# A change to a kernel

A Trainium2 kernel in raw Bass for eight cores. Each change is traced through the code before it is run; then its result is given, and at the end why.

## The inputs

From the reference program:

~~~python
D_MODEL = 1024
BATCH = 8
SEQ = 2048
DEPTH = 2
CTX_LEN = 256
GRID_W = 64
INNER = D_MODEL
HEAD_DIM = 64
A_WIDTH = INNER // 2
B_WIDTH = INNER - A_WIDTH
B_HEADS = B_WIDTH // HEAD_DIM
B_KV_HEADS = B_HEADS // 4
KV_WIDTH = B_KV_HEADS * HEAD_DIM
CONV_WIDTH = 31
Q_BLOCK = 128
ROPE_THETA = 10000.0
C_WIDTH = INNER // 2
C_GROUPS = 4
C_GROUP_DIM = C_WIDTH // C_GROUPS
D_WIDTH = INNER - C_WIDTH
D_HEADS = D_WIDTH // HEAD_DIM
NA_ROWS = 8
NA_COLS = 16
EPS = 1e-6
NEG_INF = -1e30
N_AB = (DEPTH + 1) // 2
N_CD = DEPTH // 2
AB_Q_OFF = 2 * A_WIDTH
AB_K_OFF = AB_Q_OFF + B_WIDTH
AB_V_OFF = AB_K_OFF + KV_WIDTH
AB_Z_OFF = AB_V_OFF + KV_WIDTH
AB_IN = AB_Z_OFF + INNER
CD_Q_OFF = C_WIDTH
CD_K_OFF = CD_Q_OFF + D_WIDTH
CD_V_OFF = CD_K_OFF + D_WIDTH
CD_Z_OFF = CD_V_OFF + D_WIDTH
CD_IN = CD_Z_OFF + INNER
def setup_inputs(seed: int = 0) -> dict:
    key = jax.random.key(seed)
    ks = iter(jax.random.split(key, 32))
    nrm = lambda shape, s: jax.random.normal(next(ks), shape, jnp.float32) * s
    gain = lambda shape: 1.0 + nrm(shape, 0.05)
    return {
        "x": nrm((BATCH, SEQ, D_MODEL), 1.0),
        "c": nrm((BATCH, D_MODEL), 1.0),
        "ctx": nrm((BATCH, CTX_LEN, D_MODEL), 1.0),
        "c_ctx": nrm((D_MODEL,), 1.0),
        "ab_w_ada": nrm((N_AB, D_MODEL, 3 * D_MODEL), 0.5 * D_MODEL ** -0.5),
        "ab_b_ada": nrm((N_AB, 3 * D_MODEL), 0.01),
        "ab_norm_g": gain((N_AB, D_MODEL)),
        "ab_w_in": nrm((N_AB, D_MODEL, AB_IN), D_MODEL ** -0.5),
        "ab_conv_w": nrm((N_AB, CONV_WIDTH, A_WIDTH), CONV_WIDTH ** -0.5),
        "ab_conv_b": nrm((N_AB, A_WIDTH), 0.01),
        "ab_ln_g": gain((N_AB, A_WIDTH)),
        "ab_ln_b": nrm((N_AB, A_WIDTH), 0.01),
        "ab_q_norm_g": gain((N_AB, HEAD_DIM)),
        "ab_k_norm_g": gain((N_AB, HEAD_DIM)),
        "ab_w_out": nrm((N_AB, INNER, D_MODEL), INNER ** -0.5),
        "cd_w_ada": nrm((N_CD, D_MODEL, 3 * D_MODEL), 0.5 * D_MODEL ** -0.5),
        "cd_b_ada": nrm((N_CD, 3 * D_MODEL), 0.01),
        "cd_norm_g": gain((N_CD, D_MODEL)),
        "cd_w_in": nrm((N_CD, D_MODEL, CD_IN), D_MODEL ** -0.5),
        "cd_w_fourier": nrm((N_CD, C_GROUPS, C_GROUP_DIM, C_GROUP_DIM), C_GROUP_DIM ** -0.5),
        "cd_rpb": nrm((N_CD, D_HEADS, 2 * NA_ROWS - 1, 2 * NA_COLS - 1), 0.1),
        "cd_w_out": nrm((N_CD, INNER, D_MODEL), INNER ** -0.5),
        "final_norm_g": gain((D_MODEL,)),
    }
~~~

## The kernel

This version passes the check below. Parts that the changes do not touch are left out, as marked.

~~~python
import numpy as np
from contextlib import ExitStack
import ml_dtypes
import concourse.bass as bass
import concourse.mybir as mybir
from concourse.bass_utils import run_bass_kernel_spmd
F32 = mybir.dt.float32
BF16 = mybir.dt.bfloat16
AF = mybir.ActivationFunctionType
ALU = mybir.AluOpType
AX = mybir.AxisListType
D = 1024
S = 2048
LC = 256
T = S + LC
NT = 18
NTL = 16
KC = 8
EPS = 1e-6
AB_IN = 2816
CD_IN = 3072
NEG = -30000.0
NPE = 15
BLOCKS = [(0, 512), (512, 512), (1024, 512), (1536, 512), (2048, 256)]
OB5 = [(0, 512), (512, 512), (1024, 512), (1536, 512), (2048, 271)]
KB = [(0, 4), (4, 4), (8, 4), (12, 4), (16, 2)]
class Arena:
# ... lines 28 to 33 left out
    def alloc(self, free_shape, dtype):
        n = int(np.prod(free_shape))
        sz = 4 if dtype == F32 else 2
        self.off = (self.off + 63) // 64 * 64
        nb = n * sz
        assert self.off + nb <= self.n, (self.off, nb, self.n)
        v = self.t[:, self.off // 2:(self.off + nb) // 2]
        self.off += nb
        if dtype == F32:
            v = v.bitcast(F32)
        if len(free_shape) == 2:
            v = v.rearrange("p (a b) -> p a b", a=free_shape[0])
        elif len(free_shape) == 3:
            v = v.rearrange("p (a b c) -> p a b c", a=free_shape[0], b=free_shape[1])
        return v
class Own:
    def __init__(self, sem):
        self.sem = sem
        self.n = 0
    def __call__(self, ins):
        ins.then_inc(self.sem, 1)
        self.n += 1
        return self.n
V_L = [dict(bada=16, g=40), dict(bada=60, g=84)]
V_CB, V_LNG, V_LNB = 48, 52, 56
# ... lines 59 to 100 stand in the diff
    def din(name, shape, dt=F32):
        return nc.dram_tensor(name, list(shape), dt, kind="ExternalInput").ap()
    def sb(name, shape, dt):
# ... lines 104 to 110 stand in the diff
    vecs = din("vecs", [NV, 128])
    ident_d = din("ident", [128, 128])
    rope_d = din("rope", [128, NT * 128])
    gqk_d = din("gqk", [2, 64])
    conv_w_d = din("conv_w", [31, 512])
    w_ada_d = [din("w_ada0", [D, 3072]), din("w_ada1", [D, 3072])]
    b_gate_d = [din("b_gate0", [D]), din("b_gate1", [D])]
    w_in_d = [din("w_in0", [D, AB_IN]), din("w_in1", [D, CD_IN])]
    w_out_d = [din("w_out0", [D, D]), din("w_out1", [D, D])]
    w_four_d = din("w_four", [4, 128, 128])
# ... lines 121 to 123 left out
    bm_d = din("bm", [128, 4, 2 * NP * 128])
    fg_d = din("final_g", [D])
    xs1 = nc.dram_tensor("xs1", [T, D], F32, kind="Internal").ap()
    out_d = nc.dram_tensor("out", [S, D], F32, kind="ExternalOutput").ap()
    HT = sb("HT", [128, KC, T], BF16)
    YT = sb("YT", [128, KC, T], BF16)
    W0 = sb("W0", [128, KC, 1024], BF16)
    W1 = sb("W1", [128, KC, 512], BF16)
# ... lines 132 to 134 left out
    MOD = sb("MOD", [128, 4, KC], F32)
    ident32 = sb("ident32", [128, 128], F32)
    identb = sb("identb", [128, 128], BF16)
# ... lines 138 to 145 left out
    SCB = sb("SCB", [128, KC, 2], BF16)
    CCSC = sb("CCSC", [128, 256], BF16)
    WC = sb("WC", [128, 4, 128], BF16)
    AR_BYTES = 88 * 1024
    ARt = sb("ARENA", [128, AR_BYTES // 2], BF16)
    AR = Arena(ARt, AR_BYTES)
    PSt = [stack.enter_context(nc.psum_tensor(f"PS{i}", [128, 1024], F32)) for i in range(4)]
    def bank(i):
        return PSt[i // 2][:, (i % 2) * 512:(i % 2 + 1) * 512]
    def bankb(i):
        return bank(i).bitcast(BF16)
    s_bar = sem("phase_ends")
    o_act, o_dve, o_pool = Own(sem("act_own")), Own(sem("dve_own")), Own(sem("pool_own"))
    d_w0, d_w1 = sem("w0_landed"), sem("w1_landed")
    W0_LOADS = ['ada0_0', 'ada0_2', 'ada0_4', 'conv', 'qkv', 'out0', 'ada1_0', 'ada1_2', 'ada1_4', 'four',
                'na_v', 'na1_q', 'na1_k', 'na1_z', 'na3_q', 'na3_k', 'na3_z', 'out1']
    W1_LOADS = ['ada0_1', 'ada0_3', 'ada0_5', 'convz', 'attnz', 'ada1_1', 'ada1_3', 'ada1_5', 'fourz',
                'na0_q', 'na0_k', 'na0_z', 'na2_q', 'na2_k', 'na2_z']
    w0_at = {n: 16 * (i + 1) for i, n in enumerate(W0_LOADS)}
    w1_at = {n: 16 * (i + 1) for i, n in enumerate(W1_LOADS)}
    phase_no = {}
    def phase_end(e, name):
        k = phase_no.get(name, 0) + 1
        phase_no[name] = k
        e.drain().then_inc(s_bar, 1)
        e.wait_ge(s_bar, 5 * k)
    def wload(pool, Wt, s, src, c0, n, d0=0):
        pool.dma_start(out=Wt[:, :, d0:d0 + n],
                       in_=src.rearrange("(k q) n -> q k n", q=128)[:, :, c0:c0 + n]).then_inc(s, 16)
    d_id, d_gqk, d_vl, d_cwl, d_c16 = sem("ident_landed"), sem("gqk_landed"), sem("vecs_landed"), sem("convw_landed"), sem("ccsc_wc_landed")
# ... lines 176 to 197 left out
    def dve_setup(dve):
        dve.memset(ONESM[:], 1.0 / 512.0).then_inc(su_dve, 1)
        dve.wait_ge(d_id, 16)
        dve.tensor_copy(identb[:], ident32[:]).then_inc(su_dve, 1)
# ... lines 202 to 208 left out
    def act_setup(act):
        act.wait_ge(su_dve, 3)
        act.activation(SC32[:], VT[:, 0:16], AF.Silu).then_inc(su_act, 1)
# ... lines 212 to 219 left out
    def pool_adaln(pool, l):
        for blk in range(6):
            if blk >= 2:
                pool.wait_ge(ad_pe, AD_N * l + blk - 1)
            Wt, s = (W0, d_w0) if blk % 2 == 0 else (W1, d_w1)
            wload(pool, Wt, s, w_ada_d[l], blk * 512, 512)
    def pe_adaln(pe, l):
        for blk in range(6):
            if blk % 2 == 0:
                Wt = W0
                pe.wait_ge(d_w0, w0_at[f'ada{l}_{blk}'])
            else:
                Wt = W1
                pe.wait_ge(d_w1, w1_at[f'ada{l}_{blk}'])
            if blk < 4:
                for jj in range(4):
                    j = blk * 4 + jj
                    for k in range(KC):
                        m = pe.matmul(bank(2)[:, j * 2:j * 2 + 2], Wt[:, k, jj * 128:(jj + 1) * 128], SCB[:, k, :],
                                      start=(k == 0), stop=(k == KC - 1))
                m.then_inc(ad_pe, 1)
            else:
                if blk == 4:
                    pe.wait_ge(ad_scr, l + 1)
                for wsel in range(2):
                    if blk == 5:
                        pe.wait_ge(ad_dve, 4 * l + wsel + 1)
                    for k in range(KC):
                        m = pe.matmul(bank(3 + wsel), SCR[:, wsel * 8 + k, :], Wt[:, k, 0:512],
                                      start=(k == 0), stop=(k == KC - 1))
                    m.then_inc(ad_pe, 1)
    def dve_adaln(dve, l):
        vb, vg = V_L[l]['bada'], V_L[l]['g']
        dve.tensor_copy(SCR, SC32[:, 0:16].unsqueeze(2).broadcast_to([128, 16, 128])).then_inc(ad_scr, 1)
        dve.wait_ge(d_bg, 16 * (l + 1))
        for half in range(2):
            for wsel in range(2):
                dve.wait_ge(ad_pe, AD_N * l + 4 + 2 * half + wsel + 1)
                sl = slice(half * 512, (half + 1) * 512)
                dve.tensor_tensor(GATE[:, wsel, sl], bank(3 + wsel), BG[:, sl], op=ALU.add).then_inc(ad_dve, 1)
        pm = bank(2)[:, 0:32].rearrange("p (j w) -> p j w", w=2)
        for wsel in range(2):
            o_dve(dve.tensor_tensor(MOD[:, 2 * wsel, :], pm[:, 0:8, wsel], VT[:, vb:vb + 8], op=ALU.add))
            k = o_dve(dve.tensor_tensor(MOD[:, 2 * wsel + 1, :], pm[:, 8:16, wsel], VT[:, vb + 8:vb + 16], op=ALU.add))
            dve.wait_ge(o_dve.sem, k)
            o_dve(dve.scalar_tensor_tensor(MOD[:, 2 * wsel + 1, :], MOD[:, 2 * wsel + 1, :], 1.0, VT[:, vg:vg + 8],
                                           op0=ALU.add, op1=ALU.mult))
# ... lines 267 to 273 left out
    for ph, n, m in (('norm0', NT, 2), ('out0', NT, 3), ('norm1', NT, 2), ('out1', NTL, 3)):
# ... lines 275 to 277 left out
    def xsrc(l, t):
        if l == 0:
            return x[t * 128:(t + 1) * 128, :] if t < NTL else ctx[(t - NTL) * 128:(t - NTL + 1) * 128, :]
# ... lines 281 to 287 left out
    def act_norm(act, l):
# ... lines 289 to 294 left out
        for t in range(NT):
# ... lines 296 to 299 left out
            for c in range(4):
                i = act.activation(HT[:, c, t * 128:(t + 1) * 128], bank((t % 2) * 2)[:, c * 128:(c + 1) * 128], AF.Identity,
                                   scale=MOD[:, 2 * wsel + 1, c:c + 1], bias=MOD[:, 2 * wsel, c:c + 1])
# ... lines 303 to 307 left out
    def dve_norm(dve, l):
        def scale_x(t):
            dve.wait_ge(nm_sq, NT * l + t + 1)
            dve.tensor_scalar(MSQ[:, t:t + 1], SS[:, t:t + 1], 1.0 / D, EPS, op0=ALU.mult, op1=ALU.add).then_inc(nm_msq, 1)
# ... lines 312 to 314 left out
            dve.tensor_scalar(XH[t % 2], XT[t % 2][:], RS[:, t:t + 1], None, op0=ALU.mult).then_inc(nm_xh, 1)
# ... lines 316 to 345 left out
    ND = 31 - NPE
    def pool_conv(pool):
# ... lines 348 to 352 left out
        for cc in range(4):
            if cc >= 2:
                pool.wait_ge(cv_tap, 5 * (cc - 1))
            pool.tensor_tensor(DGs[cc % 2], identb[:].unsqueeze(1).broadcast_to([128, NPE, 128]),
                               CW[:, cc, 0:NPE].unsqueeze(2).broadcast_to([128, NPE, 128]), op=ALU.mult).then_inc(cv_dg, 1)
            for bi, (b0, bn) in enumerate(BLOCKS):
# ... lines 359 to 365 left out
                pool.tensor_tensor(GLUs[cc % 2][:, pos:pos + bn], AVs[n % 2][:, 0:bn], SIGs[n % 2][:, 0:bn],
                                   op=ALU.mult).then_inc(cv_glu, 1)
# ... lines 368 to 370 left out
    def pe_conv(pe):
        n = 0
        for cc in range(4):
            for bi, (b0, bn) in enumerate(BLOCKS):
                if n == 0:
                    pe.wait_ge(d_w0, w0_at['conv'])
# ... lines 377 to 403 left out
    def act_conv(act):
        def castout(c):
            act.wait_ge(cv_dve, c + 1)
            act.activation(YT[:, c, 0:S], ACCs[c % 2][:, 0:S], AF.Copy)
            act.activation(YT[:, c, S:T], ACCs[c % 2][:, 2063:2319], AF.Copy).then_inc(cv_cast, 1)
# ... lines 409 to 469 left out
    AR.off = attn_mark
# ... lines 471 to 484 left out
    def nr_args(name):
        if name[0] == 'k':
            b = int(name[1:])
            t0, nt = KB[b]
# ... lines 489 to 495 left out
    def act_nr(act, name):
        t0, nt, hpt, src, dst, gsel, cq, sq = nr_args(name)
# ... lines 498 to 503 left out
    def pool_nr(pool, name):
        t0, nt, hpt, src, dst, gsel, cq, sq = nr_args(name)
# ... lines 506 to 508 left out
    def dve_nr(dve, name):
        t0, nt, hpt, src, dst, gsel, cq, sq = nr_args(name)
# ... lines 511 to 516 left out
        dve.tensor_scalar(SSQ[:, 0:nh], SSQ[:, 0:nh], 1.0 / 64, EPS, op0=ALU.mult, op1=ALU.add).then_inc(nr_ms, 1)
# ... lines 518 to 521 left out
        dve.tensor_tensor(qn4, src.rearrange("p t (h d) -> p t h d", h=hpt),
                          SSQ[:, 0:nh].rearrange("p (t h) -> p t h", t=nt).unsqueeze(3).broadcast_to([128, nt, hpt, 64]),
                          op=ALU.mult).then_inc(nr_rd, 1)
# ... lines 525 to 548 left out
        dve.tensor_tensor(dst[:, :, :, :, 1], ta, tb, op=ALU.add).then_inc(nr_done, 1)
# ... lines 550 to 556 left out
    def pe_kv(pe, b):
        t0, nt = KB[b]
# ... lines 559 to 566 left out
    def act_kv(act, b):
        t0, nt = KB[b]
# ... lines 569 to 578 left out
        act.activation(KRs[b % 2][:, 0:nt, :, 64:128], KRs[b % 2][:, 0:nt, :, 0:64], AF.Copy).then_inc(kv_dup, 1)
    def pe_kt(pe, b):
        t0, nt = KB[b]
# ... lines 582 to 591 left out
    def act_kt(act, b):
        t0, nt = KB[b]
        act.wait_ge(kb_pe, b + 1)
        act.activation(KT2[:, :, t0 * 128:(t0 + nt) * 128], bankb(7)[:, 0:2 * nt * 128].rearrange("p (h n) -> p h n", h=2),
                       AF.Copy).then_inc(kb_act, 1)
# ... lines 597 to 605 left out
    def dve_qt(dve, t, qs, bsel):
        qab = QABs[bsel]
        src3 = bankb(7)[:, 0:512].rearrange("p (a n) -> p a n", a=4)
        dve.wait_ge(pb_pe, t + 1)
        o_dve(dve.tensor_copy(qab[0:64, :, 0, qs * 128:(qs + 1) * 128], src3[0:64]))
        dve.tensor_copy(qab[64:128, :, 1, qs * 128:(qs + 1) * 128], src3[64:128]).then_inc(pb_dve, 1)
    def act_ln_stats(act, b):
        b0, bn = BLOCKS[b]
# ... lines 614 to 625 left out
        act.activation(MNs[b % 2][:, 0:bn], bank(0)[:, 0:bn], AF.Copy).then_inc(ln_mn, 1)
        act.wait_ge(ln_ve, b + 1)
        act.activation(VEs[b % 2][:, 0:bn], VEs[b % 2][:, 0:bn], AF.Sqrt).then_inc(ln_sd, 1)
    def pe_ln_stats(pe, b):
        b0, bn = BLOCKS[b]
# ... lines 631 to 641 left out
    def dve_ln_stats(dve, b):
        b0, bn = BLOCKS[b]
# ... lines 644 to 646 left out
        dve.scalar_tensor_tensor(VE[:, 0:bn], bank(1)[:, 0:bn], EPS, M2[:, 0:bn], op0=ALU.add, op1=ALU.subtract).then_inc(ln_ve, 1)
        dve.wait_ge(ln_sd, b + 1)
        dve.reciprocal(VE[:, 0:bn], VE[:, 0:bn]).then_inc(ln_rstd, 1)
    def pe_ln_z(pe, b):
        b0, bn = BLOCKS[b]
# ... lines 652 to 659 left out
    def act_ln_z(act, b):
        b0, bn = BLOCKS[b]
        for cc in range(4):
# ... lines 663 to 666 left out
            act.activation(SZs[b % 2][:, cc, 0:bn], bank(2 + u % 2)[:, 0:bn], AF.Silu).then_inc(lz_act, 1)
    def dve_ln_out(dve, b):
        b0, bn = BLOCKS[b]
        for cc in range(4):
# ... lines 671 to 679 left out
            dve.tensor_tensor(T1[:, 0:bn], T1[:, 0:bn], VEs[b % 2][:, 0:bn], op=ALU.mult).then_inc(lp_t, 1)
            dve.wait_ge(lp_si, u + 1)
            dve.wait_ge(lz_act, u + 1)
            dve.tensor_tensor(YT[:, cc, b0:b0 + bn], T1[:, 0:bn], SZs[b % 2][:, cc, 0:bn], op=ALU.mult).then_inc(lp_y, 1)
    def act_ln_out(act, b):
        b0, bn = BLOCKS[b]
# ... lines 686 to 697 left out
    def pe_prep(pe):
        pe.wait_ge(d_w1, w1_at['convz'])
        pe_ln_stats(pe, 0)
        pe_ln_z(pe, 0)
        pe.wait_ge(d_w0, w0_at['qkv'])
# ... lines 703 to 744 left out
    for b, (q0, qn) in enumerate(BLOCKS):
# ... lines 746 to 756 left out
    def pe_attn(pe):
        def qk(n):
            b, pr, kt, first, last = steps[n]
            qn = BLOCKS[b][1]
            if n == first_of[b] and b > 0:
                pe.wait_ge(pb_dve, BLOCKS[b][0] // 128 + qn // 128)
# ... lines 763 to 769 left out
        for n, (b, pr, kt, first, last) in enumerate(steps):
# ... lines 771 to 785 left out
            pe.matmul(bank(5)[:, 0:qn], VA3[:, kt, kv, 64:192], PTs[n % 3][:, 1, 0:qn], start=first, stop=last).then_inc(aq_pv, 1)
# ... lines 787 to 789 left out
        pe.wait_ge(d_w1, w1_at['attnz'])
# ... lines 791 to 801 left out
    def act_attn(act):
        unit = 0
        for n, (b, pr, kt, first, last) in enumerate(steps):
# ... lines 805 to 811 left out
            act.activation(PTs[n % 3][:, :, 0:qn], PSt[n % 2][:, :].rearrange("p (a n) -> p a n", a=2)[:, :, 0:qn],
                           AF.Exp).then_inc(aq_ex, 1)
            if last:
# ... lines 815 to 818 left out
                act.activation(OB[:, 0:qn], bank(5)[:, 0:qn], AF.Copy).then_inc(aq_o, 1)
# ... lines 820 to 822 left out
        for j in range(4):
            for (b0, bn) in BLOCKS:
# ... lines 825 to 829 left out
                act.activation(SZ2[n % 2][:, 0:bn], bank(6 + n % 2)[:, 0:bn], AF.Silu).then_inc(az_act, 1)
                n += 1
    def dve_attn(dve):
        unit = 0
        for n, (b, pr, kt, first, last) in enumerate(steps):
            q0, qn = BLOCKS[b]
# ... lines 836 to 844 left out
            if last:
# ... lines 846 to 850 left out
                dve.tensor_tensor(YT[64:128, 4 + pr, q0:q0 + qn], OB[64:128, 0:qn], RR[64:128, 0:qn], op=ALU.mult).then_inc(aq_y, 1)
# ... lines 852 to 855 left out
        for j in range(4):
            for (b0, bn) in BLOCKS:
                dve.wait_ge(az_act, n + 1)
                dve.tensor_tensor(YT[:, 4 + j, b0:b0 + bn], YT[:, 4 + j, b0:b0 + bn], SZ2[n % 2][:, 0:bn], op=ALU.mult).then_inc(az_y, 1)
# ... lines 860 to 874 left out
    def sp_out(sp, l):
        last = l == 1
# ... lines 877 to 908 left out
    def pe_out(pe, l):
        ntile = NTL if l == 1 else NT
        pe.wait_ge(d_w0, w0_at[f'out{l}'])
# ... lines 912 to 919 left out
    def dve_out(dve, l):
        last = l == 1
        ntile = NTL if last else NT
        def tail(t):
            dve.wait_ge(po_sq, t + 1)
            dve.tensor_scalar(MSQ[:, t:t + 1], SS[:, t:t + 1], 1.0 / D, EPS, op0=ALU.mult, op1=ALU.add).then_inc(po_ms, 1)
# ... lines 926 to 928 left out
            dve.scalar_tensor_tensor(XN[t % 4], XN[t % 4], RS[:, t:t + 1], FG, op0=ALU.mult, op1=ALU.mult).then_inc(po_y, 1)
        for t in range(ntile):
# ... lines 931 to 934 left out
            for half in range(2):
# ... lines 936 to 938 left out
                dve.tensor_tensor(OTMP[:, sl], bank(2 * (t % 2) + half), GATE[:, wsel, sl], op=ALU.mult).then_inc(po_t, 1)
                dve.wait_ge(po_t, u + 1)
                dve.tensor_tensor(XN[t % 4][:, sl], OTMP[:, sl], XT3[t % 3][:, sl], op=ALU.add).then_inc(po_xn, 1)
# ... lines 942 to 978 left out
        for kb in range(2):
# ... lines 980 to 992 left out
    def pe_four(pe):
        pe.wait_ge(d_w0, w0_at['four'])
        for t in range(NTL):
            if t >= 2:
                pe.wait_ge(ff_act, t - 1)
            for k in range(KC):
                m = pe.matmul(bank(t % 2), HT[:, k, t * 128:(t + 1) * 128], W0[:, k, 0:512], start=(k == 0), stop=(k == KC - 1))
            m.then_inc(ff_pe, 1)
        pe.wait_ge(d_c16, 32)
        pe.wait_ge(d_w1, w1_at['fourz'])
        n = 0
        for kb in range(2):
            for trig in range(2):
                u = 2 * kb + trig
                for half in range(2):
                    pe.wait_ge(d_db[n % 2], 16 * (n // 2 + 1))
                    if half == 0:
                        pe.wait_ge(ff_act, NTL)
# ... lines 1011 to 1019 left out
            mt0, mn = mirror(kb)
            for g in range(4):
                v = 4 * kb + g
                if g == 0:
                    pe.wait_ge(fd_a, 4 * (kb + 1))
                    pe.wait_ge(fd_d, 4 * (kb + 1))
# ... lines 1026 to 1034 left out
                pe_zproj(pe, g, kb * 512, 512, 4)
                pe_zproj(pe, g, mt0, mn, 5)
        pe.wait_ge(d_nyq, 16)
        for g in range(4):
            for lc in range(NTL):
                m = pe.matmul(bank(0)[:, g * 2:g * 2 + 2], Fm[:, lc, g * 128:(g + 1) * 128], NYQ, start=(lc == 0), stop=(lc == NTL - 1))
# ... lines 1041 to 1051 left out
    def act_four(act):
        for t in range(NTL):
            act.wait_ge(ff_pe, t + 1)
            act.activation(Fm[:, t, :], bank(t % 2), AF.Copy).then_inc(ff_act, 1)
        n = 0
        for kb in range(2):
            for trig in range(2):
                u = 2 * kb + trig
                act.wait_ge(fdb_pe, 2 * (u + 1))
                if kb == 1:
                    act.wait_ge(fc_pe, 4)
                for g in (0, 2):
                    act.activation(PQ[:, trig, g, :], bank(g), AF.Copy).then_inc(fd_a, 1)
            mt0, mn = mirror(kb)
            for g in range(4):
                v = 4 * kb + g
# ... lines 1068 to 1070 left out
                act.activation(UB, bank(4), AF.Copy).then_inc(fc_u, 1)
# ... lines 1072 to 1074 left out
                act.activation(SZa[:, 0:512], bank(4), AF.Silu).then_inc(fz_act, 1)
                act.wait_ge(fz_pe, 2 * v + 2)
                act.activation(SZb[:, 0:mn], bank(5)[:, 0:mn], AF.Silu).then_inc(fz_act, 1)
        act.wait_ge(fn_pe, 1)
        act.activation(PN, bank(0)[:, 0:8].rearrange("p (g n) -> p g n", g=4), AF.Copy).then_inc(fn_act, 1)
        for g in range(4):
            act.wait_ge(fn_pe, 2 * g + 2)
            act.activation(FRN, bank(1)[:, 0:2], AF.Copy).then_inc(fn_act, 1)
# ... lines 1083 to 1085 left out
            act.activation(SZN, bank(3)[:, 0:2], AF.Silu).then_inc(fz_act, 1)
    def dve_four(dve):
        for kb in range(2):
            for trig in range(2):
                u = 2 * kb + trig
                dve.wait_ge(fdb_pe, 2 * (u + 1))
                if kb == 1:
# ... lines 1093 to 1095 left out
            for g in range(4):
                v = 4 * kb + g
                b0 = kb * 512
# ... lines 1099 to 1101 left out
                dve.tensor_tensor(FRa, UB, bank(5), op=ALU.add).then_inc(fc_fr, 1)
                dve.tensor_tensor(FRb, UB, bank(5), op=ALU.subtract).then_inc(fc_fr, 1)
                dve.wait_ge(fw_pe, v + 1)
                dve.wait_ge(fz_act, 2 * v + 1)
                dve.tensor_tensor(YT[:, g, b0:b0 + 512], bank(6), SZa, op=ALU.mult).then_inc(fy, 1)
                dve.wait_ge(fz_act, 2 * v + 2)
                if kb == 0:
                    dve.tensor_tensor(YT[:, g, 2047:1536:-1], bank(7)[:, 1:512], SZb[:, 510::-1], op=ALU.mult).then_inc(fy, 1)
                else:
                    dve.tensor_tensor(YT[:, g, 1536:1024:-1], bank(7)[:, 0:512], SZb[:, 511::-1], op=ALU.mult).then_inc(fy, 1)
        for g in range(4):
            dve.wait_ge(fn_pe, 2 * g + 3)
            dve.wait_ge(fz_act, 16 + g + 1)
# ... lines 1115 to 1303 stand in the diff
            sp_setup(sp)
            phase_end(sp, 'sp')
            sp_adaln(sp, 0)
            phase_end(sp, 'sp')
            sp_norm(sp, 0)
            phase_end(sp, 'sp')
            phase_end(sp, 'sp')
            sp_prep(sp)
            phase_end(sp, 'sp')
            phase_end(sp, 'sp')
# ... lines 1314 to 1324 left out
        def _(pe):
# ... lines 1326 to 1349 left out
        def _(act):
# ... lines 1351 to 1372 left out
        def _(dve):
# ... lines 1374 to 1397 left out
        def _(pool):
# ... lines 1399 to 1450 left out
def _bm_tables(rpb, plist):
    NP = len(plist)
# ... lines 1453 to 1458 left out
    for pi, key in enumerate(plist):
        n = 0
        for qr in range(2):
            for kr in range(2):
                ok, dr = key[n]
# ... lines 1464 to 1471 left out
_CACHE = {}
def kernel(x, c, ctx, c_ctx, ab_w_ada, ab_b_ada, ab_norm_g, ab_w_in, ab_conv_w, ab_conv_b,
# ... lines 1474 to 1479 left out
    nc, plist = _CACHE['nc']
# ... lines 1481 to 1507 left out
~~~

## The check

Each version is built for the chip and then run in the instruction-level simulator with its race detector on. The run must end, and the outputs must be finite and agree with the reference within bounds. A version can fail by a data race, a semaphore race, a deadlock, NaN or inf, wrong values, a read of memory that it has not written, or a refusal by the build. The simulator fills memory that was never written with NaN and refuses most reads of bytes that still belong to an earlier tile.

## Change 1, to the kernel above

~~~diff
--- before.py
+++ after.py
@@ -59,42 +59,41 @@
 NV = 92
 def na_patterns():
     rows = 32
-    pats = {}
-    plist = []
-    tiles = []
-    for i in range(16):
-        js = []
+    def seen(i, j):
+        key = []
+        for qr in range(2):
+            r = 2 * i + qr
+            rs = min(max(r - 4, 0), rows - 8)
+            for kr in range(2):
+                R = 2 * j + kr
+                key.append((True, R - r + 7) if rs <= R < rs + 8 else (False, -1))
+        return tuple(key)
+    def any_seen(i, j):
+        return any(ok for ok, _ in seen(i, j))
+    table = [seen(0, 3), seen(0, 2), seen(8, 9), seen(8, 8), seen(8, 7), seen(8, 6),
+             seen(8, 10), seen(8, 9), seen(8, 8), seen(8, 7), seen(15, 13), seen(15, 12)]
+    packs = []
+    for G in range(4):
+        pieces = []
         for j in range(16):
-            key = []
-            anyv = False
-            for qr in range(2):
-                r = 2 * i + qr
-                rs = min(max(r - 4, 0), rows - 8)
-                for kr in range(2):
-                    R = 2 * j + kr
-                    ok = rs <= R < rs + 8
-                    anyv |= ok
-                    key.append((ok, R - r + 7 if ok else -1))
-            if not anyv:
-                continue
-            key = tuple(key)
-            if key not in pats:
-                pats[key] = len(plist)
-                plist.append(key)
-            js.append((j, pats[key]))
-        tiles.append(js)
-    order = [8, 7, 4, 0, 1, 2, 3, 5, 4, 0, 1, 6]
-    tiles2 = []
-    for js in tiles:
-        seq = [pt for _, pt in js]
-        s0 = None
-        for st in range(len(order) - len(seq) + 1):
-            if order[st:st + len(seq)] == seq:
-                s0 = st
-                break
-        assert s0 is not None, seq
-        tiles2.append([(j, s0 + n) for n, (j, _) in enumerate(js)])
-    return [plist[o] for o in order], tiles2
+            tiles = [i for i in range(4 * G, 4 * G + 4) if any_seen(i, j)]
+            if tiles:
+                want = [seen(i, j) for i in tiles]
+                s0 = [a for a in range(len(table)) if table[a:a + len(want)] == want][0]
+                pieces.append((j, tiles[0], len(tiles), s0))
+        pieces.sort(key=lambda pc: -pc[2])
+        bins = []
+        for pc in pieces:
+            for bn in bins:
+                if sum(x[2] for x in bn) + pc[2] <= 4:
+                    bn.append(pc)
+                    break
+            else:
+                bins.append([pc])
+        ctx = [[(16, 4 * G, 4, 0, 0)], [(17, 4 * G, 4, 0, 0)]]
+        packs.append(ctx + [[(j, i0, n, s0, sum(x[2] for x in bn[:c])) for c, (j, i0, n, s0) in enumerate(bn)] for bn in bins])
+    assert len({len(pk) for pk in packs}) == 1
+    return table, packs
 def build():
     nc = bass.Bass("TRN2", target_bir_lowering=False)
     stack = ExitStack()
@@ -104,7 +103,7 @@
         return stack.enter_context(nc.sbuf_tensor(name, list(shape), dt))
     def sem(name):
         return stack.enter_context(nc.semaphore(name))
-    plist, na_tiles = na_patterns()
+    plist, na_packs = na_patterns()
     NP = len(plist)
     x = din("x", [S, D])
     ctx = din("ctx", [LC, D])
@@ -1115,189 +1114,235 @@
             dve.tensor_tensor(YT[:, g, 1024:1025], bank(2)[:, 0:1], SZN[:, 0:1], op=ALU.mult).then_inc(fn_y, 1)
     d_eb = [sem("bias0_landed"), sem("bias1_landed")]
     nz, nv_pe, nv_a, nv_d = sem("na_zeroed"), sem("na_v_projected"), sem("na_v_by_act"), sem("na_v_by_dve")
-    nk_pe, nk_act, nb_ex = sem("na_qk_projected"), sem("na_qk_copied"), sem("na_bias_exp")
-    ns_pe, ne_a, ne_m, np_pe = sem("na_scores"), sem("na_exp"), sem("na_biased"), sem("na_pv")
-    no_r, no_y, no_t, no_c = sem("na_recip"), sem("na_yb"), sem("na_transposed"), sem("na_yt")
-    ng_pe, ng_a, ng_y = sem("na_gate_projected"), sem("na_gate_silu"), sem("na_gate_applied")
+    nf_pe, nk_a, nq_d, nt_a, nz_d = (sem("na_projected"), sem("na_k_copied"), sem("na_q_copied"), sem("na_gate_tanh"),
+                                     sem("na_gate_ready"))
+    nb_ex, ns_pe, ne_a, ne_m, np_pe = sem("na_bias_exp"), sem("na_scores"), sem("na_exp"), sem("na_biased"), sem("na_pv")
+    no_a, no_d, no_r, no_g, no_n = sem("na_o_by_act"), sem("na_o_by_dve"), sem("na_recip"), sem("na_gate_divided"), sem("na_y")
     AR.reset()
-    VA = AR.alloc([NT, 8, 65], BF16)
-    KN = AR.alloc([T], BF16)
-    QB = AR.alloc([NTL, 2, 128], BF16)
-    EBGs = [AR.alloc([2, NP, 128], BF16)]
-    PT = [AR.alloc([7, 2, 128], BF16), AR.alloc([7, 2, 128], BF16)]
-    YB = AR.alloc([128], BF16)
-    RINV = AR.alloc([2], F32)
-    NSZ = AR.alloc([512], F32)
-    EBGs.append(AR.alloc([2, NP, 128], BF16))
-    def Jof(i):
-        return na_tiles[i] + [(16, None), (17, None)]
-    def nW(hg):
-        return (W1, d_w1, w1_at) if hg % 2 == 0 else (W0, d_w0, w0_at)
+    VA = AR.alloc([NT, 4, 192], BF16)
+    KNs = [AR.alloc([T], BF16), AR.alloc([T], BF16)]
+    QBs = [AR.alloc([S], BF16), AR.alloc([S], BF16)]
+    EBGs = [AR.alloc([2, NP, 128], BF16), AR.alloc([2, NP, 128], BF16)]
+    PT = [AR.alloc([2, 512], BF16) for _ in range(3)]
+    NSZ = [AR.alloc([512], F32), AR.alloc([512], F32)]
+    NTH = AR.alloc([512], F32)
+    NO = AR.alloc([512], F32)
+    ND = AR.alloc([512], F32)
+    STEPS = []
+    for hg in range(4):
+        for G in range(4):
+            for p, pack in enumerate(na_packs[G]):
+                STEPS.append((hg, G, p, pack))
+    PER_HG = len(STEPS) // 4
+    LASTP = len(na_packs[0]) - 1
+    biased = {}
+    for n, (hg, G, p, pack) in enumerate(STEPS):
+        if p >= 2:
+            biased[n] = len(biased) + 1
+    FILLS = [('k', 0, b) for b in range(5)] + [('q', 0, b) for b in range(4)]
+    fill_at = {}
+    for hg in range(4):
+        beside = [('k', b) for b in range(5)] + [('q', b) for b in range(4)]
+        for G in range(4):
+            n0 = hg * PER_HG + G * (LASTP + 1)
+            fill_at[n0 + 1] = len(FILLS)
+            FILLS.append(('z', hg, G))
+            if hg < 3:
+                for sp_, _ in zip((3, 4, 6) if G == 0 else (3, 5), range(3)):
+                    kind, b = beside.pop(0)
+                    fill_at[n0 + sp_] = len(FILLS)
+                    FILLS.append((kind, hg + 1, b))
+    def nth_of(f):
+        return len([1 for g in FILLS[:f] if g[0] == FILLS[f][0]]) + 1
+    def W_of(hg):
+        return (W1, 0, d_w1, w1_at[f'na{hg}_z']) if hg % 2 == 0 else (W0, 512 if hg == 1 else 0, d_w0, w0_at[f'na{hg}_z'])
     def pool_na(pool):
         wload(pool, W0, d_w0, w_in_d[1], 1536, 512)
-        pool.memset(QB, 0.0).then_inc(nz, 1)
         for hg in range(4):
-            Wn, s, _ = nW(hg)
-            if hg == 1:
+            Wn, c0, sw, _ = W_of(hg)
+            if hg == 2:
+                pool.wait_ge(nf_pe, fill_at[3 * (LASTP + 1) + 1] + 1)
+            if hg == 3:
                 pool.wait_ge(nv_pe, NT)
+            wload(pool, Wn, sw, w_in_d[1], 512 + hg * 128, 128, c0)
+            wload(pool, Wn, sw, w_in_d[1], 1024 + hg * 128, 128, c0 + 128)
+            wload(pool, Wn, sw, w_in_d[1], 2560 + hg * 128, 128, c0 + 256)
             if hg >= 2:
-                pool.wait_ge(ng_pe, 4 * (hg - 1))
-            wload(pool, Wn, s, w_in_d[1], 512 + hg * 128, 128, 0)
-            wload(pool, Wn, s, w_in_d[1], 1024 + hg * 128, 128, 128)
-            wload(pool, Wn, s, w_in_d[1], 2560 + hg * 128, 128, 256)
-            if hg >= 2:
-                pool.wait_ge(ne_m, NTL * (hg - 1))
+                pool.wait_ge(ne_m, biased[PER_HG * (hg - 1) - 1])
             pool.dma_start(out=EBGs[hg % 2], in_=bm_d[:, hg, :].rearrange("p (h a q) -> p h a q", h=2, q=128)).then_inc(d_eb[hg % 2], 16)
     def pe_na(pe):
         pe.wait_ge(d_w0, w0_at['na_v'])
         for t in range(NT):
-            if t >= 2:
+            if t >= 4:
                 if t % 2 == 0:
-                    pe.wait_ge(nv_a, t // 2)
+                    pe.wait_ge(nv_a, t // 2 - 1)
                 else:
-                    pe.wait_ge(nv_d, t // 2)
+                    pe.wait_ge(nv_d, t // 2 - 1)
             for k in range(KC):
-                m = pe.matmul(bank(6 + t % 2), HT[:, k, t * 128:(t + 1) * 128], W0[:, k, 0:512], start=(k == 0), stop=(k == KC - 1))
+                m = pe.matmul(bank(4 + t % 4), HT[:, k, t * 128:(t + 1) * 128], W0[:, k, 0:512], start=(k == 0), stop=(k == KC - 1))
             m.then_inc(nv_pe, 1)
-        def scores(hg, i):
-            u = NTL * hg + i
-            if u > 0:
-                pe.wait_ge(ne_a, u)
-            for idx, (j, pat) in enumerate(Jof(i)):
-                m = pe.matmul(bank(idx // 2)[:, (idx % 2) * 256:(idx % 2 + 1) * 256], KN[:, j * 128:(j + 1) * 128], QB[:, i, :, :],
-                              start=True, stop=True)
+        def fill(f):
+            kind, hg, b = FILLS[f]
+            Wn, c0, sw, at = W_of(hg)
+            if f == 0 or (kind, b) == ('k', 0):
+                pe.wait_ge(sw, at)
+            if f == 0:
+                pe.wait_ge(nv_a, 9)
+            elif f == 1:
+                pe.wait_ge(nv_d, 9)
+            elif FILLS[f - 2][0] == 'k':
+                pe.wait_ge(nk_a, nth_of(f - 2))
+            elif FILLS[f - 2][0] == 'q':
+                pe.wait_ge(nq_d, nth_of(f - 2))
+            else:
+                pe.wait_ge(nz_d, nth_of(f - 2))
+            w0 = c0 + {'q': 0, 'k': 128, 'z': 256}[kind]
+            t0, tn = BLOCKS[b]
+            for k in range(KC):
+                m = pe.matmul(bank(6 + f % 2)[:, 0:tn], Wn[:, k, w0:w0 + 128], HT[:, k, t0:t0 + tn], start=(k == 0), stop=(k == KC - 1))
+            m.then_inc(nf_pe, 1)
+        def scores(n):
+            hg, G, p, pack = STEPS[n]
+            if n % PER_HG == 0:
+                pe.wait_ge(nk_a, 5 * (hg + 1))
+                pe.wait_ge(nq_d, 4 * (hg + 1))
+            if n >= 2:
+                pe.wait_ge(ne_a, n - 1)
+            for (j, i0, ni, s0, o) in pack:
+                for h in range(2):
+                    m = pe.matmul(PSt[n % 2][:, h * 512 + o * 128:h * 512 + (o + ni) * 128], KNs[hg % 2][64 * h:64 * (h + 1), j * 128:(j + 1) * 128],
+                                  QBs[hg % 2][64 * h:64 * (h + 1), i0 * 128:(i0 + ni) * 128], start=True, stop=True)
             m.then_inc(ns_pe, 1)
-        def yb_transpose(hg, i):
-            u = NTL * hg + i
-            pe.wait_ge(no_y, u + 1)
-            if i > 0:
-                pe.wait_ge(no_c, u)
-            pe.transpose(bankb(6)[:, 0:128], YB, identb[:]).then_inc(no_t, 1)
-        n = 0
-        for hg in range(4):
-            Wn, s, at = nW(hg)
-            pe.wait_ge(s, at[f'na{hg}_z'])
-            for b, (b0, bn) in enumerate(BLOCKS + BLOCKS[:4]):
-                w0 = 128 if b < 5 else 0
-                if hg == 0 and b < 2:
-                    if b == 0:
-                        pe.wait_ge(nv_a, 9)
-                    else:
-                        pe.wait_ge(nv_d, 9)
-                elif b < 2:
-                    pe.wait_ge(ng_a, 4 * hg - 1 + b)
-                elif b == 5:
-                    pe.wait_ge(nk_act, 9 * hg + 5)
-                elif b != 6:
-                    pe.wait_ge(nk_act, 9 * hg + b - 1)
-                for k in range(KC):
-                    m = pe.matmul(bank(6 + (b if b < 5 else b - 5) % 2)[:, 0:bn], Wn[:, k, w0:w0 + 128], HT[:, k, b0:b0 + bn],
-                                  start=(k == 0), stop=(k == KC - 1))
-                m.then_inc(nk_pe, 1)
-            pe.wait_ge(nk_act, 9 * hg + 9)
-            scores(hg, 0)
-            for i in range(NTL):
-                u = NTL * hg + i
-                if i + 1 < NTL:
-                    scores(hg, i + 1)
-                if i > 0:
-                    yb_transpose(hg, i - 1)
-                pe.wait_ge(ne_m, u + 1)
-                pob = 4 + i % 2
-                if u >= 2:
-                    pe.wait_ge(no_y, u - 1)
-                J = Jof(i)
+        def values(n):
+            hg, G, p, pack = STEPS[n]
+            u = 4 * hg + G
+            if p == 0 and u > 0:
+                pe.wait_ge(no_a, u)
+                pe.wait_ge(no_d, u)
+            if p >= 2:
+                pe.wait_ge(ne_m, biased[n])
+            else:
+                pe.wait_ge(ne_a, n + 1)
+            for c, (j, i0, ni, s0, o) in enumerate(pack):
+                q0 = (i0 - 4 * G) * 128
+                last = p == LASTP and c == len(pack) - 1
                 for h in range(2):
-                    for idx, (j, pat) in enumerate(J):
-                        m = pe.matmul(bank(pob)[:, h * 65:(h + 1) * 65], PT[i % 2][:, idx, h, :], VA[:, j, 2 * hg + h, :],
-                                      start=(idx == 0), stop=(idx == len(J) - 1))
-                m.then_inc(np_pe, 1)
-            yb_transpose(hg, NTL - 1)
-            for kb in range(4):
-                if kb == 0:
-                    pe.wait_ge(no_c, NTL * (hg + 1))
-                if kb >= 2:
-                    pe.wait_ge(ng_a, 4 * hg + kb - 1)
-                for k in range(KC):
-                    m = pe.matmul(bank(6 + kb % 2), Wn[:, k, 256:384], HT[:, k, kb * 512:(kb + 1) * 512], start=(k == 0), stop=(k == KC - 1))
-                m.then_inc(ng_pe, 1)
+                    m = pe.matmul(bank(4 + h)[:, q0:q0 + ni * 128], VA[:, j, hg, 64 * h:64 * h + 128], PT[n % 3][:, h, o * 128:(o + ni) * 128],
+                                  start=(p == 0), stop=last, skip_group_check=True)
+            m.then_inc(np_pe, 1)
+        for f in range(9):
+            fill(f)
+        scores(0)
+        for n in range(len(STEPS)):
+            if n + 1 < len(STEPS):
+                scores(n + 1)
+            if n in fill_at:
+                fill(fill_at[n])
+            if n >= 1:
+                values(n - 1)
+        values(len(STEPS) - 1)
     def act_na(act):
         for t in range(0, NT, 2):
             if t == 0:
-                act.wait_ge(nz, 2)
+                act.wait_ge(nz, 1)
             act.wait_ge(nv_pe, t + 1)
-            act.activation(VA[:, t, :, 0:64], bank(6).rearrange("p (h d) -> p h d", h=8), AF.Copy).then_inc(nv_a, 1)
-        for hg in range(4):
-            EBG = EBGs[hg % 2]
+            act.activation(VA[:, t].rearrange("p a (c d) -> p a c d", d=64)[:, :, 0:3:2, :],
+                           bank(4 + t % 4).rearrange("p (a c d) -> p a c d", a=4, c=2), AF.Copy).then_inc(nv_a, 1)
+        def bias_exp(hg):
             act.wait_ge(d_eb[hg % 2], 16 * (hg // 2 + 1))
-            act.activation(EBG, EBG, AF.Exp).then_inc(nb_ex, 1)
-            for b, (b0, bn) in enumerate(BLOCKS):
-                act.wait_ge(nk_pe, 9 * hg + b + 1)
-                act.activation(KN[:, b0:b0 + bn], bank(6 + b % 2)[:, 0:bn], AF.Copy).then_inc(nk_act, 1)
-            for b, (b0, bn) in enumerate(BLOCKS[:4]):
-                act.wait_ge(nk_pe, 9 * hg + 5 + b + 1)
-                src3 = bank(6 + b % 2).rearrange("p (t n) -> p t n", t=4)
-                t0 = b0 // 128
-                act.activation(QB[0:64, t0:t0 + 4, 0, :], src3[0:64], AF.Copy, scale=0.125)
-                act.activation(QB[64:128, t0:t0 + 4, 1, :], src3[64:128], AF.Copy, scale=0.125).then_inc(nk_act, 1)
-            for i in range(NTL):
-                u = NTL * hg + i
-                nj = len(Jof(i))
-                n0 = min(nj, 4)
-                act.wait_ge(ns_pe, u + 1)
-                if u >= 2:
-                    act.wait_ge(np_pe, u - 1)
-                e = act.activation(PT[i % 2][:, 0:n0], PSt[0][:, 0:n0 * 256].rearrange("p (j h q) -> p j h q", h=2, q=128), AF.Exp)
-                if nj > 4:
-                    e = act.activation(PT[i % 2][:, 4:nj], PSt[1][:, 0:(nj - 4) * 256].rearrange("p (j h q) -> p j h q", h=2, q=128), AF.Exp)
-                e.then_inc(ne_a, 1)
-            for kb in range(4):
-                act.wait_ge(ng_pe, 4 * hg + kb + 1)
-                if 4 * hg + kb > 0:
-                    act.wait_ge(ng_y, 4 * hg + kb)
-                act.activation(NSZ, bank(6 + kb % 2), AF.Silu).then_inc(ng_a, 1)
+            act.activation(EBGs[hg % 2], EBGs[hg % 2], AF.Exp).then_inc(nb_ex, 1)
+        def from_fill(f):
+            kind, hg, b = FILLS[f]
+            t0, tn = BLOCKS[b]
+            if kind == 'k':
+                act.wait_ge(nf_pe, f + 1)
+                if hg >= 2:
+                    act.wait_ge(ns_pe, PER_HG * (hg - 1))
+                act.activation(KNs[hg % 2][:, t0:t0 + tn], bank(6 + f % 2)[:, 0:tn], AF.Copy).then_inc(nk_a, 1)
+            elif kind == 'z':
+                act.wait_ge(nf_pe, f + 1)
+                if nth_of(f) > 1:
+                    act.wait_ge(nz_d, nth_of(f) - 1)
+                act.activation(NTH, bank(6 + f % 2), AF.Tanh, scale=0.5).then_inc(nt_a, 1)
+        def from_unit(u):
+            act.wait_ge(np_pe, (LASTP + 1) * (u + 1))
+            if u > 0:
+                act.wait_ge(no_n, u)
+            act.activation(NO[0:64], bank(4)[0:64], AF.Copy)
+            act.activation(ND[0:64], bank(4)[64:128], AF.Copy).then_inc(no_a, 1)
+        bias_exp(0)
+        for f in range(9):
+            from_fill(f)
+        for n, (hg, G, p, pack) in enumerate(STEPS):
+            used = 128 * sum(piece[2] for piece in pack)
+            act.wait_ge(ns_pe, n + 1)
+            if n >= 3:
+                act.wait_ge(np_pe, n - 2)
+            act.activation(PT[n % 3][:, :, 0:used], PSt[n % 2][:, :].rearrange("p (h q) -> p h q", h=2)[:, :, 0:used],
+                           AF.Exp).then_inc(ne_a, 1)
+            if n - 1 in fill_at:
+                from_fill(fill_at[n - 1])
+            if n >= 2 and STEPS[n - 2][2] == LASTP:
+                from_unit(4 * STEPS[n - 2][0] + STEPS[n - 2][1])
+            if hg < 3 and G == 2 and p == 2:
+                bias_exp(hg + 1)
+        from_unit(15)
     def dve_na(dve):
-        dve.memset(VA, 1.0).then_inc(nz, 1)
-        dve.wait_ge(nz, 2)
+        dve.memset(VA, 2.0).then_inc(nz, 1)
+        dve.wait_ge(nz, 1)
         for t in range(1, NT, 2):
             dve.wait_ge(nv_pe, t + 1)
-            dve.tensor_copy(VA[:, t, :, 0:64], bank(7).rearrange("p (h d) -> p h d", h=8)).then_inc(nv_d, 1)
-        def normalise(hg, i):
-            u = NTL * hg + i
-            po3 = bank(4 + i % 2)[:, 0:130].rearrange("p (h d) -> p h d", h=2)
-            dve.wait_ge(np_pe, u + 1)
-            dve.reciprocal(RINV, po3[:, :, 64]).then_inc(no_r, 1)
+            dve.tensor_copy(VA[:, t].rearrange("p a (c d) -> p a c d", d=64)[:, :, 0:3:2, :],
+                            bank(4 + t % 4).rearrange("p (a c d) -> p a c d", a=4, c=2)).then_inc(nv_d, 1)
+        def from_fill(f):
+            kind, hg, b = FILLS[f]
+            t0, tn = BLOCKS[b]
+            if kind == 'q':
+                dve.wait_ge(nf_pe, f + 1)
+                if hg >= 2:
+                    dve.wait_ge(ns_pe, PER_HG * (hg - 1))
+                dve.tensor_scalar(QBs[hg % 2][:, t0:t0 + tn], bank(6 + f % 2)[:, 0:tn], 0.125, None, op0=ALU.mult).then_inc(nq_d, 1)
+            elif kind == 'z':
+                dve.wait_ge(nt_a, nth_of(f))
+                if nth_of(f) > 2:
+                    dve.wait_ge(no_n, nth_of(f) - 2)
+                dve.scalar_tensor_tensor(NSZ[(nth_of(f) - 1) % 2], NTH, 1.0, bank(6 + f % 2), op0=ALU.add, op1=ALU.mult).then_inc(nz_d, 1)
+        def divide(u):
+            dve.wait_ge(np_pe, (LASTP + 1) * (u + 1))
+            if u > 0:
+                dve.wait_ge(no_n, u)
+            dve.tensor_copy(ND[64:128], bank(5)[0:64])
+            dve.tensor_copy(NO[64:128], bank(5)[64:128]).then_inc(no_d, 1)
+            dve.wait_ge(no_d, u + 1)
+            dve.wait_ge(no_a, u + 1)
+            dve.reciprocal(ND, ND).then_inc(no_r, 1)
+        def finish(u):
+            hg, G = u // 4, u % 4
             dve.wait_ge(no_r, u + 1)
-            if u > 0:
-                dve.wait_ge(no_t, u)
-            dve.tensor_tensor(YB.rearrange("p (h d) -> p h d", h=2), po3[:, :, 0:64], RINV.unsqueeze(2).broadcast_to([128, 2, 64]),
-                              op=ALU.mult).then_inc(no_y, 1)
-        def to_yt(hg, i):
-            dve.wait_ge(no_t, NTL * hg + i + 1)
-            dve.tensor_copy(YT[:, 4 + hg, i * 128:(i + 1) * 128], bankb(6)[:, 0:128]).then_inc(no_c, 1)
-        for hg in range(4):
-            EBv = EBGs[hg % 2].rearrange("p h a q -> p a h q")
-            for i in range(NTL):
-                u = NTL * hg + i
-                if i > 0:
-                    normalise(hg, i - 1)
-                J = Jof(i)
-                nl = len(J) - 2
-                s0 = J[0][1]
-                if i == 0:
-                    dve.wait_ge(nb_ex, hg + 1)
-                dve.wait_ge(ne_a, u + 1)
-                dve.tensor_tensor(PT[i % 2][:, 0:nl], PT[i % 2][:, 0:nl], EBv[:, s0:s0 + nl], op=ALU.mult).then_inc(ne_m, 1)
-                if i > 0:
-                    to_yt(hg, i - 1)
-            normalise(hg, NTL - 1)
-            to_yt(hg, NTL - 1)
-            for kb in range(4):
-                b0 = kb * 512
-                dve.wait_ge(ng_a, 4 * hg + kb + 1)
-                if kb == 0:
-                    dve.wait_ge(no_c, NTL * (hg + 1))
-                dve.tensor_tensor(YT[:, 4 + hg, b0:b0 + 512], YT[:, 4 + hg, b0:b0 + 512], NSZ, op=ALU.mult).then_inc(ng_y, 1)
+            dve.wait_ge(nz_d, u + 1)
+            dve.tensor_tensor(NSZ[u % 2], NSZ[u % 2], ND, op=ALU.mult).then_inc(no_g, 1)
+            dve.wait_ge(no_g, u + 1)
+            dve.tensor_tensor(YT[:, 4 + hg, G * 512:(G + 1) * 512], NO, NSZ[u % 2], op=ALU.mult).then_inc(no_n, 1)
+        for f in range(9):
+            from_fill(f)
+        for n, (hg, G, p, pack) in enumerate(STEPS):
+            if n % PER_HG == 2:
+                dve.wait_ge(nb_ex, hg + 1)
+            if p >= 2:
+                dve.wait_ge(ne_a, n + 1)
+                EB = EBGs[hg % 2].rearrange("p h a q -> p h (a q)")
+                for (j, i0, ni, s0, o) in pack:
+                    m = dve.tensor_tensor(PT[n % 3][:, :, o * 128:(o + ni) * 128], PT[n % 3][:, :, o * 128:(o + ni) * 128],
+                                          EB[:, :, s0 * 128:(s0 + ni) * 128], op=ALU.mult)
+                m.then_inc(ne_m, 1)
+            if n - 1 in fill_at:
+                from_fill(fill_at[n - 1])
+            if n >= 2 and STEPS[n - 2][2] == LASTP:
+                divide(4 * STEPS[n - 2][0] + STEPS[n - 2][1])
+            if n >= 3 and STEPS[n - 3][2] == LASTP:
+                finish(4 * STEPS[n - 3][0] + STEPS[n - 3][1])
+        divide(15)
+        finish(15)
     with nc.Block() as block:
         @block.sync
         def _(sp):
~~~

### Trace

1. The diff, hunk by hunk.
 - `na_patterns` now returns a fixed 12-entry `table` and `packs` per group of four query tiles. `NP` stays 12, and `build` takes `na_packs`.
 - Semaphores are renamed: `nf_pe`, `nk_a`, `nq_d`, `nt_a`, `nz_d`, `no_*`.
 - The arena now holds VA [18,4,192], two KN, two QB, two EBG, three PT [2,512], two NSZ, and NTH, NO, ND.
 - `STEPS`, `FILLS`, `fill_at` and `W_of` are new. For hg 1, W0 is used at column 512.
 - `pool_na` changes its waits. `pe_na` uses banks 4-7 for V, 0-3 for scores, 4-5 for values and 6-7 for fills.
 - `act_na` and `dve_na` are rewritten: Tanh for the gate, division after the values.

2. Do the packs build? For group 0, key tiles j=0..5 have 3,4,4,4,2,1 query tiles. j=0 wants offsets 0,-1 and partial -2, found at table index 3. j=3 wants +3, full +2, +1, 0, found at index 0. j=4 is found at 6. First fit gives bins 4,4,4,3+1,2, which is five.
 Group 1 has sizes 1,2,3,4,4,3,2,1 and gives 4,4,3+1,3+1,2+2, five again. Group 2 repeats it. In group 3, j=12 is found at 8, j=13 at 7, j=14 and j=15 at 6, and the sizes 1,2,4,4,4,3 give five. With two context packs every group has 7, so the `assert` holds. `PER_HG` is 28 and `LASTP` is 6.

3. Does the arena fit? 27648 + 9216 + 8192 + 12288 + 6144 + 4096 + 6144 = 73728 bytes, against 90112. It fits with room.

4. Loads next. Old code for hg 1 had `pool.wait_ge(nv_pe, NT)` ahead of the W0 loads; that wait now stands under `if hg == 3`. Pool's queue begins:
 - `wload(pool, W0, d_w0, ..., 1536, 512)`, the load `na_v`;
 - three W1 loads for hg 0 and the EBG 0 load;
 - for hg 1, with no wait, three loads into W0 columns 512, 640 and 768, each with `then_inc` on `d_w0`.
 The bytes are disjoint: `na_v` fills 0..511 and hg 1 fills 512..895 of 1024. So no data overlap arises here.

5. What about the count on `d_w0`? `W0_LOADS` puts `four` at index 9 and `na_v` at 10, so `w0_at['na_v']` is 176, and `na1_q`, `na1_k`, `na1_z` are 192, 208, 224. PE starts with `pe.wait_ge(d_w0, w0_at['na_v'])`, thus 176. At phase start `d_w0` is 160, since PE waited for `four` earlier.
 Does anything hold `na1_q` back until 176 has been met by `na_v` alone? Pool's only instructions between are DMA starts. None waits for `d_w0`, for `nv_pe` or for PE. All four loads can be in flight together, each adding 16.

6. Does queue order rescue it? The Trainium skill's DMA page says two DMAs through one engine are not ordered in their writes, nothing orders the 16 engines, and two in-flight DMAs sharing one semaphore let a wait pass before the earlier has fully landed. For example, twelve completions of `na_v` plus four of `na1_q` make 176 while four engines' shares of `na_v` are missing. The strongly ordered increment on each engine covers only that engine.
 The wait for 176 can therefore be met by different increments. PE would then read W0[:, k, 0:512] with part of it not landed. This is a semaphore race on the page's own terms, present whatever the timing, since no edge orders the increments.

7. Are the other shared counts like this? For W1, hg 0's three loads are waited as one total, `w1_at['na0_z']`, so all three must land. The hg 2 loads follow `nf_pe >= fill_at[22] + 1`, by which PE has passed its W1 wait and read the last na0 weights. The hg 3 loads to W0 come later in the queue still, after `ne_m` of step 27, by which the na1 total of 224 was met at the hg 1 `k` fill. `d_eb` is split by parity and reload waits for `ne_m`. Only the `na_v` wait is intermediate.

8. PSUM: is V evacuation safe? At t=4 PE waits `nv_a` 1, the copy of t=0 from bank 4; at t=5, `nv_d` 1. t=16 and 17 reuse banks 4 and 5. Fill 0 waits `nv_a` 9 and fill 1 `nv_d` 9, before any values into banks 4 and 5. Later fills wait for the reader of fill f-2; a `z` fill's two readers are chained by `nt_a`, then `nz_d`.

9. Do accumulation groups keep their bits? p=0 is the context piece, all 512 columns, `start=(p == 0)`; p=1..6 accumulate into set columns. Scores of h=0 and h=1 come from different row halves but go to different banks of `PSt[n % 2]`, so the row-tile collision that the PSUM page names does not arise.

10. Does the loop stall? At the unit boundary n=8, PE has issued scores(9), then the fill, then values(7), which waits `no_a` 1. ACT at n=8 takes step 8's scores, then `from_unit(0)` needing `np_pe` 7, given by values(6) at n=7. No cycle. PT slot reuse waits `np_pe` n-2, which covers step n-3.

11. Gate arithmetic: VA holds 2.0 in columns 64..127, so ND is twice the sum, and `(tanh + 1) * z` is twice silu. The factors cancel. NSZ is held by `no_n`; the read of ND in `finish` follows `no_r`.

12. One more name: `ND = 31 - NPE` exists in `build`, and the new `ND` rebinds it before the Block runs. If a convolution body reads `ND` when called, it would meet an access pattern instead of 16. Those bodies are left out, so this stays open and carries little weight.

13. Weighing. The arithmetic, packing, banks and slots close. The finding is step 5: three hg 1 loads lost their wait and share `d_w0` with `na_v`, whose wait at 176 is now intermediate. It applies on every schedule and is met at the first instruction of `pe_na`. A stale read of W0 would be its consequence, ranked behind it; the rebinding in step 12 ranks next as an unseen possibility. The forecast is a semaphore race.

Verdict before the run: it fails with a semaphore race (chance of passing: 6 in 100).

### Result

The version failed with a semaphore race.

~~~text
SemaphoreRace: PE (I-5479) waits for semaphore $104 w0_landed >= 176, which can be met by Pool (I-12319) (incremented it to 176) and also by Pool (I-12326) (incremented it to 224): on hardware the wait may pass after either.
~~~

## Trying a fix

Step 5 found it: I-5479 is PE's wait for `w0_at['na_v']`, 176; I-12319 is the `na_v` load and I-12326 the last `na1` load, reaching 224. The `hg == 1` loads need an order after that wait, which the first `nv_pe` increment supplies.

~~~diff
--- before.py
+++ after.py
@@ -1161,4 +1161,6 @@
         for hg in range(4):
             Wn, c0, sw, _ = W_of(hg)
+            if hg == 1:
+                pool.wait_ge(nv_pe, 1)
             if hg == 2:
                 pool.wait_ge(nf_pe, fill_at[3 * (LASTP + 1) + 1] + 1)
~~~

PE raises `nv_pe` to 1 only after passing 176, so all three later increments follow that wait. The columns stay disjoint, so 1 suffices in place of `NT`. No cycle arises: the first V tile needs only `na_v`, queued earlier. The 224 wait is passed before the `nf_pe` count that releases later loads. A fault hidden behind the race, or a use of the rebound `ND` in left-out lines, is the remaining risk. Chance of passing: 85 in 100.

The patched version passed the check.

The pass confirms that ordering the `hg == 1` loads after PE's first `nv_pe` increment removes the race, though the patched version was not run on a chip. This cures the fault. It gives up the overlap of the hg 1 weight loads with the `na_v` load and the first V tile, and holds the EBG 1 load behind them in Pool's queue. The columns from 512 stay in use, and `NT` is not needed there. The printed code shows no other place to mend.

## Why change 1 failed

A count that DMAs in flight raise may be waited for at an intermediate total only if each later increment is ordered after that wait, or after the increments that it counts. Two DMAs in flight give neither, as the Trainium skill's page "DMA: Bandwidth & Descriptors" explains.

Before the change, `if hg == 1:` with `pool.wait_ge(nv_pe, NT)` gave that order. A chip could project V from weights not yet landed; that was not run.

The trace in hindsight. The forecast of a semaphore race was right, by the real cause. Step 5 decided it, and step 6 supplied the partial-completion rule.

The pack lists of step 2, the arena total of step 3 and the counts in steps 7, 8 and 10 hold when recounted.

Step 12 left open whether rebinding `ND` breaks a convolution body that is not printed. The patched version keeps the rebinding and passed, so it does no harm under this check. The split of twelve and four engine completions in step 6 was an illustration, and no run tested it.

To carry over. When a wait before a DMA is moved because the new load's bytes no longer overlap, check whether that load still counts on the same semaphore as an earlier load whose intermediate total someone waits for. Disjoint columns do not separate the counts.
